# A change to a kernel

A Trainium2 kernel in raw Bass. Each change is traced through the code before it is run; then its result is given, and at the end why.

## The inputs

From the reference program:

~~~python
D_MODEL = 2048
BATCH = 1
SEQ = 256
DEPTH = 1
CHUNK = 64
D_MIX = D_MODEL
NORM_EPS = 1e-6
DSA_WIDTH = D_MIX // 2
DSA_HEAD_DIM = 128
DSA_HEADS = DSA_WIDTH // DSA_HEAD_DIM
IDX_HEADS = 16
IDX_DIM = 64
TOPK_MAX = 256
ROPE_THETA = 10000.0
RWKV_WIDTH = D_MIX - DSA_WIDTH
RWKV_HEAD_DIM = 64
RWKV_HEADS = RWKV_WIDTH // RWKV_HEAD_DIM
DECAY_LORA = 64
AICL_LORA = 64
GATE_LORA = 160
GN_EPS = 64e-5
N_GROUPS = 4
EXPERTS_PER_GROUP = 4
N_EXPERTS = N_GROUPS * EXPERTS_PER_GROUP
TOP_K_IN_GROUP = 2
D_EXPERT = 512
DSA_SPLITS = (DSA_WIDTH, DSA_WIDTH, DSA_WIDTH, IDX_HEADS * IDX_DIM, IDX_DIM, IDX_HEADS)
RWKV_SPLITS = (RWKV_WIDTH, DECAY_LORA, RWKV_WIDTH, RWKV_WIDTH, AICL_LORA, GATE_LORA)
DSA_COLS = sum(DSA_SPLITS)
RWKV_COLS = sum(RWKV_SPLITS)
IN_COLS = DSA_COLS + RWKV_COLS
A_HEADS = 8
A_EXPAND = 128
A_HEAD_V = 128
A_WIDTH = A_HEADS * A_EXPAND
A_CHUNK = 16
B_GROUPS = ((128, 1), (512, 4), (2048, 16))
B_HEADS_PER_GROUP = 4
B_HEAD_DIM = 64
C_WIDTH = 768
def setup_inputs(seed=0):
    out = dict(first_inputs(seed))
    for name, value in second_inputs(seed + 1).items():
        if name != "x":
            out[name + "_2"] = value
    return out
def setup_inputs(seed=0):
    import zlib
    import numpy as np
    out = dict(_drawn_inputs(seed))
    spreads = {}
    factors = {'q_gain': 7.277,
     'k_gain': 8.0,
     'k_k': 22.336,
     'k_a': 3.0,
     'ln_x_w': 6.824,
     'ln_x_b': 26.91,
     'b_route_group': 8.0,
     'b_route_expert': 29.315,
     'rel_bias_2': 49.662,
     'mix_norm_pre_2': 5.194,
     'mix_norm_post_2': 86.251,
     'b_gate_2': 37.926,
     'hgrn_norm_w_2': 53.989,
     'conv_b_2': 64.0,
     'conv_ln_g_2': 200.0,
     'conv_ln_b_2': 200.0,
     'mlp_norm_pre_2': 21.656,
     'mlp_norm_post_2': 88.651,
     'g_ffn': 4.797}
    for name, (base, spread) in spreads.items():
        noise = np.random.default_rng([zlib.crc32(name.encode()), seed]).standard_normal(out[name].shape)
        drawn = base * np.exp(spread * noise) if base else spread * noise
        out[name] = __import__('jax').numpy.asarray(drawn.astype(out[name].dtype))
    for name, factor in factors.items():
        out[name] = (out[name] * factor).astype(out[name].dtype)
    return out
~~~

## The kernel

This version passes the check below. Parts that the changes do not touch are left out, as marked.

~~~python
from contextlib import ExitStack
import numpy as np
import concourse.bass as bass
from concourse import mybir
F32 = mybir.dt.float32
F32R = mybir.dt.float32r
U32 = mybir.dt.uint32
ALU = mybir.AluOpType
ACT = mybir.ActivationFunctionType
AX = mybir.AxisListType
P = 128
D = 2048
S = 256
T = S // P
KT = D // P
RING = 8
FEW = 4
KC = 4
NB = 512
HD, NH = 128, 8
IH, ID = 16, 64
AW = NH * HD
RH, RN = 16, 64
TOPK = 64
QCH = 64
# ... lines 26 to 29 left out
W1 = IN1 // 24
NG, EPG = 4, 4
NE = NG * EPG
FE = 512
SLICES = 16
GH, GK = 8, 128
GW = GH * GK
BH, BD = 12, 64
# ... lines 38 to 40 left out
CT = CW // P
# ... lines 42 to 65 left out
        block = u // (2 * h) == w // (2 * h)
# ... lines 67 to 111 left out
        self.engine, self.sem, self.n = engine, sem, 0
# ... lines 113 to 122 left out
        self.loads, self.uses = [0] * RING, [0] * RING
    def packed(self, cols, slots):
        flat = self.buf[:].rearrange("p s k n -> p (s k n)")
        return flat[:, 0:slots * KC * cols].rearrange("p (s k n) -> p s k n", s=slots, n=cols)
    def load(self, sp, slot, src, k, cols=NB, view=None):
        sp.wait_ge(self.free[slot], k)
        dst = (self.buf if view is None else view)[:, slot, :, 0:cols]
        sp.dma_start(dst, src).then_inc(self.full[slot], 16)
    def first(self, sp, src, slots=RING, begin=0, view=None):
        for j in range(begin, slots):
            ap = src(0, j)
            self.load(sp, j, ap, self.loads[j] + 1, ap.shape[-1], view)
            self.loads[j] += 1
    def rest(self, sp, src, iters, body, slots=RING):
        per, base = body // slots, [n - 1 for n in self.loads]
        if iters > 1:
            with sp.Fori(0, iters - 1) as i:
                for j in range(slots, body + slots):
                    ap = src(i, j) if j < body else src(i + 1, j - body)
                    self.load(sp, j % slots, ap, i * per + (base[j % slots] + j // slots + 1), ap.shape[-1])
        for j in range(slots, body):
            ap = src(iters - 1, j)
            self.load(sp, j % slots, ap, base[j % slots] + (iters - 1) * per + j // slots + 1, ap.shape[-1])
        for n in range(slots):
            self.loads[n] = base[n] + iters * per
    def done(self, engine, j, i, body, slots=RING):
        engine.wait_ge(self.free[j % slots], i * (body // slots) + (self.uses[j % slots] + j // slots + 2))
    def used(self, iters, body, slots=RING):
        for n in range(slots):
            self.uses[n] += iters * body // slots
class Split:
    HALF = KC // 2
    def __init__(self, stage, ring, act, body, ready=None, slots=RING, width=NB, view=None):
        self.view = ring.buf if view is None else view
        self.ring, self.act, self.body, self.nc = ring, act, body, stage.chip.nc
        self.ready, self.slots = ready is not None, slots
        self.w = [stage.sb(f"w_{n}", [P, 4, self.HALF, width], F32R) for n in ("hi", "lo")]
        self.a = ready if self.ready else [stage.sb(f"a_{n}", [P, KT, S], F32R) for n in ("hi", "lo")]
# ... lines 161 to 165 left out
    def begin_scalar(self, sc, cols=lambda j: NB):
        for q in range(4):
            ks = slice(q * KC, (q + 1) * KC)
            self.nc.scalar.copy(self.a[0][:, ks], self.act[:, ks]).then_inc(self.act_hi, 1)
            if q < 2:
                self.hi(sc, q, 0, cols(q))
    def begin_vector(self, ve, cols=lambda j: NB):
        for q in range(4):
            ks = slice(q * KC, (q + 1) * KC)
            ve.wait_ge(self.act_hi, q + 1)
            self.nc.vector.tensor_tensor(self.a[1][:, ks], self.act[:, ks], self.a[0][:, ks].bitcast(F32),
                                         ALU.subtract).then_inc(self.act_lo, 1)
            if q < 2:
                self.lo(ve, q, 0, cols(q))
    def begin_tensor(self, pe):
        pe.sem_inc(self.half_used, 2)
# ... lines 182 to 189 left out
    def chunks(self, make, engine, i, first, last, cols=lambda j: NB):
        for j in range(first, last):
            make(engine, j, i, cols(j))
# ... lines 193 to 196 left out
    def done(self, engine, j, i=0):
        self.ring.done(engine, j, i, self.body, self.slots)
    def half_done(self, engine, j):
        engine.wait_ge(self.half_used, j + 3)
    def hi_half(self, sc, j, half, i, cols=NB):
        ring, slot = self.ring, j % self.slots
# ... lines 203 to 210 left out
    def hi(self, sc, j, i, cols=NB):
        for half in range(2):
            self.hi_half(sc, j, half, i, cols)
    def lo_half(self, ve, j, half, i, cols=NB):
# ... lines 215 to 218 left out
    def lo(self, ve, j, i, cols=NB):
        for half in range(2):
            self.lo_half(ve, j, half, i, cols)
    def use_half(self, pe, j, half, out, parts, k0, first, last, cols=NB, tiles=T, i=0):
# ... lines 223 to 233 left out
    def use(self, pe, j, i, out, parts, k0, first, last, cols=NB, tiles=T):
        if not self.ready:
            pe.wait_ge(self.act_lo, k0 // KC + 1)
        for half in range(2):
            self.use_half(pe, j, half, out, parts, k0, first and half == 0, last and half == 1, cols, tiles, i)
# ... lines 239 to 252 left out
def root(nc, x, y, asked, rooted):
    nc.scalar.wait_ge(asked, 1)
    nc.scalar.activation(y, x, ACT.Sqrt).then_inc(rooted, 1)
class Chip:
    def __init__(self, nc, ctx, dram):
        self.nc, self.dram = nc, dram
        self.psum = ctx.enter_context(nc.psum_tensor("psum", [P, 8, 512], F32))
        self.const = ctx.enter_context(nc.sbuf_tensor("const", [P, MAIN], F32))
        self.ring = Ring(nc, lambda n: ctx.enter_context(nc.semaphore(n)),
                         ctx.enter_context(nc.sbuf_tensor("ring", [P, RING, KC, NB], F32)))
        self.cols = ctx.enter_context(nc.sbuf_tensor("cols", [P, P], F32))
        self.warm = ctx.enter_context(nc.sbuf_tensor("warm", [P, 1], F32))
    def c(self, name):
        at, n = COL[name]
        return self.const[:, at:at + n]
    def warm_root(self):
        self.nc.scalar.activation(self.warm[:], self.c("ones")[:, 0:1], ACT.Sqrt)
class Stage:
    def __init__(self, chip, name):
        self.chip, self.name, self.ctx, self.sems = chip, name, ExitStack(), []
# ... lines 273 to 280 left out
    def sb(self, name, shape, dt=F32):
        return self.ctx.enter_context(self.chip.nc.sbuf_tensor(f"{self.name}_{name}", shape, dt))
    def sem(self, name):
        self.sems.append(self.chip.nc.alloc_semaphore(f"{self.name}_{name}"))
        return self.sems[-1]
    def steps(self, engine, name):
        return Steps(engine, self.sem(name))
CC = {}
# ... lines 289 to 294 left out
def load_parameters(chip, x, y, sums, zero, first_weights):
    nc, ring, d = chip.nc, chip.ring, chip.dram
    with Stage(chip, "par") as st:
        rows = st.sb("rows", [P, P])
        loaded, rows_in, turned, cleared = (st.sem(n) for n in ("loaded", "rows_in", "turned", "cleared"))
        x_in = [st.sem(f"x_in{t}") for t in range(T)]
        with nc.Block() as block:
            @block.sync
            def _(sp):
                src = d["x"][0].rearrange("(t p) n -> t p n", p=P)
                for t in range(T):
                    sp.dma_start(x[:, t], src[t]).then_inc(x_in[t], 16)
                ring.first(sp, first_weights, 3, 0, ring.packed(W1, FEW))
            @block.tensor
            def _(pe):
                for slot in range(RING):
                    pe.sem_inc(ring.free[slot], 1)
                pe.wait_ge(loaded, 16)
                pe.wait_ge(rows_in, 16 * len(CC))
                nc.tensor.transpose(chip.psum[:, 0, 0:NPAR], rows[0:NPAR, :],
                                    chip.c("ident")[0:NPAR, 0:NPAR]).then_inc(turned, 1)
            @block.vector
            def _(ve):
                nc.vector.memset(zero, 0.0).then_inc(cleared, 1)
                ve.wait_ge(turned, 1)
                nc.vector.tensor_copy(chip.cols[:, 0:NPAR], chip.psum[:, 0, 0:NPAR]).then_inc(cleared, 1)
            @block.scalar
            def _(sc):
                sc.dma_start(chip.const[:], d["consts"][:, 0:MAIN]).then_inc(loaded, 16)
# ... lines 324 to 328 left out
                sc.wait_ge(loaded, 16)
                chip.warm_root()
                for t in range(T):
                    sc.wait_ge(x_in[t], 16)
                    nc.scalar.activation(y[:, t], x[:, t], ACT.Square, accum_out=sums[:, t])
class Normed:
    def __init__(self, chip, st, x, y, sums, out, gain, shift=None):
        self.chip, self.x, self.y, self.sums, self.out, self.gain, self.shift = chip, x, y, sums, out, gain, shift
        self.mean, self.rs, self.tmp = (st.sb(f"n_{n}", [P, T]) for n in ("mean", "rs", "tmp"))
        self.dve, self.asked, self.rooted, self.scaled, self.turned, self.left, self.left2 = (
            st.sem(f"n_{n}") for n in ("dve", "asked", "rooted", "scaled", "turned", "left", "left2"))
        self.groups = KT // 2
    def bank(self, g):
        return self.chip.psum[:, 2 + g % 6]
    def root(self):
        root(self.chip.nc, self.mean[:], self.rs[:], self.asked, self.rooted)
# ... lines 345 to 354 left out
    def tensor(self, pe):
        nc = self.chip.nc
        for g in range(self.groups):
            pe.wait_ge(self.scaled, T * (g // 2 + 1))
            if g >= 6:
                pe.wait_ge((self.left, self.left2)[g % 2], (g - 6) // 2 + 1)
            turn(nc, pe, self.bank(g), self.chip.c("ident"),
                 [self.y[:, t, k * P:(k + 1) * P] for k in (2 * g, 2 * g + 1) for t in range(T)], self.turned)
# ... lines 363 to 395 left out
class Modulation:
    def __init__(self, chip, ctx):
        nc = chip.nc
        self.chip, self.used, self.loaded, self.left, self.start = chip, 0, 0, 0, 0
        self.row = ctx.enter_context(nc.sbuf_tensor("ada_row", [P, NB], F32))
        self.copied, self.stored = (ctx.enter_context(nc.semaphore(f"ada_{n}")) for n in ("copied", "stored"))
# ... lines 402 to 417 stand in the diff
        for j in range(self.SPARE):
# ... lines 419 to 446 stand in the diff
        self.loaded += RING
    def end(self, upto):
        ring, n = self.chip.ring, (upto - self.start) // RING
        ring.loads, ring.uses = [x + n - 1 for x in self.loads], [x + n for x in self.uses]
    def load(self, sp, upto):
        for j in range(self.loaded, upto):
            self.chip.ring.load(sp, j % RING, self.source(0, 0), self.loads[j % RING] + (j - self.start) // RING)
            self.loaded += 1
    def use(self, pe, n):
        ring, nc = self.chip.ring, self.chip.nc
        for j in range(self.used, self.used + n):
            part, k = divmod(j, KT)
            if k == 0 and part:
                pe.wait_ge(self.copied, part)
            pe.wait_ge(ring.full[j % RING], 16 * (self.uses[j % RING] + (j - self.start) // RING + 1))
# ... lines 462 to 464 left out
            mm.then_inc(ring.free[j % RING], 1)
        self.used += n
    def leave(self, sc):
        last = self.left * KT + KT - 1
        sc.wait_ge(self.chip.ring.free[last % RING], self.uses[last % RING] + (last - self.start) // RING + 2)
        self.row_out(sc)
    def row_out(self, sc):
        part, nc = self.left, self.chip.nc
        if part:
            sc.wait_ge(self.stored, 16 * part)
        nc.scalar.copy(self.row[:], self.bank(part)).then_inc(self.copied, 1)
        sc.wait_ge(self.copied, part + 1)
        to = self.chip.dram["mod"][0, part * D:(part + 1) * D].rearrange("(b n) -> b n", n=NB)
        sc.dma_start(to, self.row[0:P:32]).then_inc(self.stored, 16)
        self.left += 1
def row(ap):
    return ap.partition_broadcast(P).rearrange("p a n -> p (a n)")
def rwkv(chip, mixT, ada, next_weights):
    nc, d, bank = chip.nc, chip.dram, chip.psum
# ... lines 484 to 493 left out
    with Stage(chip, "rw") as st:
# ... lines 495 to 499 left out
        bonus, norm, stat, newton = (st.sb(n, [P, T, RH]) for n in ("bonus", "norm", "stat", "newton"))
        lam = st.sb("lam", [P, Q, 2 * T])
        mask = lambda n: masks[:, COL[n][0] - RW0:COL[n][0] - RW0 + H]
        part = lambda i, n=1: pool_[:, 2048 * i:2048 * (i + n)]
# ... lines 504 to 518 left out
        flat = lambda a: a.rearrange("p t n -> p (t n)")
# ... lines 520 to 528 left out
        (small_in, ups_in, gup_in, k_in, rows_in, r_in, rk_in, masks_in, v_in, dve, pool_dve, ones_in, mixed, small,
         turned, made, sig, asked, rooted, cum, gate_left, lam_made, exps, act, ready) = (st.sem(n) for n in (
# ... lines 531 to 540 left out
        with nc.Block() as block:
            @block.sync
            def _(sp):
# ... lines 544 to 558 left out
                sp.dma_start(cur[:, :, R0:R0 + AW], at(1, 0, AW)).then_inc(r_in, 16)
                sp.dma_start(prev[:, :, R0:R0 + AW], at(0, 0, AW)).then_inc(r_in, 16)
# ... lines 561 to 566 stand in the diff
                step = Steps(po, pool_dve)
                nc.gpsimd.memset(low[LW:LW + 1, 0:2], 1.0).then_inc(ones_in, 1)
# ... lines 569 to 579 left out
            def _(ve):
# ... lines 581 to 596 left out
                ve.sem_inc(asked, 1)
                ve.wait_ge(r_in, 48)
                shift(R0, AW)
                ve.wait_ge(rooted, 1)
# ... lines 601 to 678 left out
            def _(sc):
# ... lines 680 to 685 left out
                for j, dst in enumerate((sig_w, rate)):
                    for t in range(T):
# ... lines 688 to 698 stand in the diff
                c4 = bank[:, 0:4].rearrange("p (t b) n -> p t b n", t=T)
                two = lambda a: a.rearrange("p t (b n) -> p t b n", b=2)
                nc.scalar.activation(tmp, tmp, ACT.Exp).then_inc(act, 1)
                for dst, sign in ((fall, -1.0), (grow[:], 1.0)):
# ... lines 703 to 713 stand in the diff
                sc.dma_start(mu_v[:], mu_of(2 * AW + LW, AW)).then_inc(v_in, 16)
# ... lines 715 to 724 left out
                for c in range(2 * T):
# ... lines 726 to 728 left out
                    nc.scalar.copy(y[sp_, t].rearrange("p (q h c) -> p h q c", h=2, c=RN),
# ... lines 730 to 736 stand in the diff
                        mm = nc.tensor.transpose(bank[0:n, j, t * P:(t + 1) * P], cur[:, t, at_:at_ + n], chip.c("ident"))
# ... lines 738 to 758 left out
                for t in range(T):
# ... lines 760 to 764 left out
                    for b in range(2):
                        n = slice(b * 512, (b + 1) * 512)
# ... lines 767 to 773 stand in the diff
                                              sig_w[:, t, q * P:(q + 1) * P], chip.c("decay_all"), start=True, stop=True)
                mm.then_inc(lam_made, 1)
                ada.use(pe, 8)
                pe.wait_ge(lam_made, 2)
                pe.wait_ge(gate_left, 2)
                for f in range(16):
                    a, i = divmod(f, 4)
                    x = (kk[:], rate[:], r, k)[a]
# ... lines 782 to 787 stand in the diff
                    for j in range(4):
                        q, t = 2 * i + j // 2, j % 2
# ... lines 790 to 800 stand in the diff
                        for cp in range(2):
# ... lines 802 to 930 left out
        rows_in, dve, asked, rooted, ready, turned, left = (
            st.sem(n) for n in ("rows_in4", "dve4", "asked4", "rooted4", "ready4", "turned4", "left4"))
        with nc.Block() as block:
            @block.sync
# ... lines 935 to 942 stand in the diff
                step = Steps(ve, dve)
                step(nc.vector.tensor_reduce(stat[:], heads(y), AX.X, ALU.add))
                step(nc.vector.tensor_scalar(stat[:], stat[:], 1.0 / RN, None, ALU.mult))
                step(nc.vector.tensor_tensor(heads(y), heads(y), over(stat[:], 3, RN), ALU.subtract))
                step(nc.vector.tensor_tensor(sq[:], y, y, ALU.mult))
                step(nc.vector.tensor_reduce(stat[:], heads(sq[:]), AX.X, ALU.add))
# ... lines 949 to 951 left out
                step(nc.vector.tensor_tensor(heads(y), heads(y), over(norm[:], 3, RN), ALU.mult))
# ... lines 953 to 956 left out
                step(nc.vector.tensor_tensor(sq[:], y, gate[:], ALU.mult))
# ... lines 958 to 964 stand in the diff
                        kt, t = 2 * g + q // T, q % T
                        mm = nc.tensor.transpose(bank[:, g, q * P:(q + 1) * P], sq[:, t, kt * P:(kt + 1) * P], chip.c("ident"))
                    mm.then_inc(turned, 1)
# ... lines 968 to 1020 stand in the diff
    def __init__(self, chip, st):
        self.d = chip.dram
        self.w, self.b = st.sb("w", [P, KT, NG + NE]), st.sb("b", [P, NG + NE])
        self.masks = st.sb("masks", [P, NCONST - RT0])
        self.w_in, self.b_in, self.masks_in = (st.sem(n) for n in ("w_in", "b_in", "masks_in"))
    def load(self, sp):
        w, b, d = self.w, self.b, self.d
        sp.dma_start(w[:, :, 0:NG], d["w_route_group"][0].rearrange("(k p) n -> p k n", p=P)).then_inc(self.w_in, 16)
        sp.dma_start(w[:, :, NG:], d["w_route_expert"][0].rearrange("(k p) n -> p k n", p=P)).then_inc(self.w_in, 16)
        sp.dma_start(b[:, 0:NG], row(d["b_route_group"])).then_inc(self.b_in, 16)
        sp.dma_start(b[:, NG:], row(d["b_route_expert"])).then_inc(self.b_in, 16)
        sp.dma_start(self.masks[:], d["consts"][:, RT0:NCONST]).then_inc(self.masks_in, 16)
def normed_parts(chip, name, x, y, parts, gain, ada, inputs):
    nc, bank = chip.nc, chip.psum
    with Stage(chip, name) as st:
        mean, scale, tmp = st.sb("mean", [P, T]), st.sb("scale", [P, T]), st.sb("tmp", [P, T])
        summed, dve, asked, rooted, scaled, turned, hi_made, lo_made = (
            st.sem(n) for n in ("summed", "dve", "asked", "rooted", "scaled", "turned", "hi_made", "lo_made"))
        groups = KT // 2
        src = lambda k: bank[:, k // 2 % 4, k % 2 * S:(k % 2 + 1) * S]
        with nc.Block() as block:
            @block.sync
            def _(sp):
                inputs.load(sp)
                ada.load(sp, 96)
            @block.scalar
            def _(sc):
                for t in range(T):
                    nc.scalar.activation(y[:, t], x[:, t], ACT.Square, accum_out=mean[:, t:t + 1]).then_inc(summed, 1)
                root(nc, mean[:], scale[:], asked, rooted)
                for g in range(groups):
                    sc.wait_ge(turned, g + 1)
                    for k in (2 * g, 2 * g + 1):
                        ins = nc.scalar.activation(parts[0][:, k], src(k), ACT.Identity, scale=gain[:, k:k + 1])
                    ins.then_inc(hi_made, 1)
# ... lines 1056 to 1070 left out
            def _(pe):
                ada.use(pe, 8)
                pe.wait_ge(scaled, T)
                for g in range(groups):
                    if g >= 4:
                        pe.wait_ge(lo_made, g - 3)
                    for q in range(2 * T):
                        k, t = 2 * g + q // T, q % T
                        mm = nc.tensor.transpose(bank[:, g % 4, q * P:(q + 1) * P], y[:, t, k * P:(k + 1) * P],
                                                 chip.c("ident"))
                    mm.then_inc(turned, 1)
class Routing:
    def __init__(self, ctx, nc):
        sb = lambda n, s, dt=F32: ctx.enter_context(nc.sbuf_tensor(f"rt_{n}", s, dt))
        self.parts = [sb(f"a_{n}", [P, KT, S], F32R) for n in ("hi", "lo")]
        self.slot_parts = [sb(f"s_{n}", [P, KT, SLOTS], F32R) for n in ("hi", "lo")]
# ... lines 1087 to 1102 left out
def route(chip, y, rt, back, gain, ada, inputs, source):
    nc, d, bank = chip.nc, chip.dram, chip.psum
    N = NG + NE
    with Stage(chip, "route") as st:
        w, b, masks, w_in, b_in, masks_in = inputs.w, inputs.b, inputs.masks, inputs.w_in, inputs.b_in, inputs.masks_in
        w_parts = [st.sb(f"w_{n}", [P, KT, N], F32R) for n in ("hi", "lo")]
# ... lines 1109 to 1119 left out
        (w_hi, w_lo, made, copied, turned, dve, gone, exps, picked, counted, slotted, weighed,
         backs, gathered, hi_made, lo_made) = (
            st.sem(n) for n in ("w_hi", "w_lo", "made", "copied", "turned", "dve", "shifted",
# ... lines 1123 to 1127 left out
        spare = (5, 6, 7, 0)
        gather = lambda k: bank[:, spare[k % 4], 0:SLOTS]
        with nc.Block() as block:
            @block.sync
            def _(sp):
                sp.wait_ge(ordered, 1)
                chip.ring.first(sp, expert_chunk(sp, rt, source))
            @block.tensor
            def _(pe):
# ... lines 1137 to 1142 left out
                pe.wait_ge(copied, 1)
# ... lines 1144 to 1157 left out
                pe.wait_ge(ada.copied, 6)
# ... lines 1159 to 1278 left out
    nc, ring, bank, d = chip.nc, chip.ring, chip.psum, chip.dram
    n_up, one = 8, 12
    last = len(ROUNDS) - 1
    body = len(ROUNDS) * one
    base = lambda s: n_up + s * one
    rank = lambda s: ROUNDS[s][0]
    tiles = lambda s: T if rank(s) == 0 else 1
# ... lines 1286 to 1289 left out
        split = Split(st, ring, None, body, ready=rt.parts)
        heT = [st.sb(f"heT_{n}", [P, KC, S], F32R) for n in ("hi", "lo")]
# ... lines 1292 to 1303 left out
        flat = lambda k: bank[:, 4 + k].rearrange("p (k s) -> p k s", k=2)
# ... lines 1305 to 1307 left out
            def _(sp):
                chunk = expert_chunk(sp, rt, source)
                sp.wait_ge(ada.stored, 16 * 6)
                sp.dma_start(mod_rows, d["mod"][0:1].rearrange("a (r p) -> (a r) p", p=P)).then_inc(mod_in, 16)
                sp.dma_start(mod_bias, d["b_ada_2"].rearrange("a (r p) -> (a r) p", p=P)).then_inc(mod_in, 16)
                ring.rest(sp, chunk, 1, body)
                ring.first(sp, next_weights, FEW)
# ... lines 1315 to 1472 left out
    nc, ring, bank, d = chip.nc, chip.ring, chip.psum, chip.dram
    flat = act[:].rearrange("p (t k) s -> p t (k s)", t=T)
# ... lines 1475 to 1478 left out
    body, last = one * per, SLICES - 1
    rounds, left = divmod(last, per)
    pair = lambda b: 4 if b % 2 == 0 else 6
    base = lambda e: n_up + e * one
    at = lambda i, e, step, first: i * (per * step) + (e * step + first)
    with Stage(chip, "mlp") as st:
        split = Split(st, ring, act, body)
        n_sums = st.sb("n_sums", [P, T, 2])
        norm = Normed(chip, st, x, out, n_sums[:], act, gain, shift)
# ... lines 1488 to 1492 left out
        heT = [st.sb(f"heT_{n}", [P, KC, S], F32R) for n in ("hi", "lo")]
# ... lines 1494 to 1497 left out
        rows_in, dve, squared, asked, rooted, summed, stored = (
            st.sem(n) for n in ("rows_in", "dve", "squared", "asked", "rooted", "summed", "stored"))
# ... lines 1500 to 1673 left out
        mm = nc.tensor.transpose(bank[:, q * P:(q + 1) * P], x, ident)
# ... lines 1675 to 1677 left out
class Ticks:
    def __init__(self, *parts):
        self.now, self.parts = 0, [[part, next(part)] for part in parts]
    def __call__(self):
        for item in self.parts:
            while item[1] is not None and item[1] <= self.now:
                item[1] = next(item[0], None)
        self.now += 1
    def rest(self):
        while any(due is not None for _, due in self.parts):
            self()
# ... lines 1689 to 1701 left out
        self.chip = chip
# ... lines 1703 to 1717 left out
    def tensor(self, pe):
        yield 4
        pe.wait_ge(self.wide, 1)
        for h in range(BH):
            yield 4 + h
            if h >= 4:
                pe.wait_ge(self.vecs, h - 3)
            self.chip.nc.tensor.matmul(self.chip.psum[:, 4 + h % 4, 0:BVEC], self.tabw[:, h], self.hot[:, h // BGH],
                                       start=True, stop=True).then_inc(self.made, 1)
# ... lines 1727 to 1742 left out
        self.chip, self.start, self.stored = chip, start, stored
# ... lines 1744 to 1755 left out
        self.end = start + self.TAPS + 2 * CK
# ... lines 1757 to 1767 left out
        chip, nc, bank = self.chip, self.chip.nc, self.chip.psum
# ... lines 1769 to 1788 left out
        nc, bank = self.chip.nc, self.chip.psum
# ... lines 1790 to 1804 left out
        nc, bank, acc, step = self.chip.nc, self.chip.psum, self.acc, Steps(ve, self.dve)
# ... lines 1806 to 1812 left out
        n, done = step.n, CT // 2
# ... lines 1814 to 1850 left out
        self.chip, self.yT, self.start, self.stored = chip, yT, start, stored
# ... lines 1852 to 1865 left out
        self.stat, self.rs, self.nt = (tiled(rooms.flat(small + n * T * GH, T * GH), GH) for n in range(3))
# ... lines 1867 to 1874 left out
        self.after = start + self.FIRST + self.EACH * self.LEVELS
# ... lines 1876 to 1885 left out
        part = lambda j: d["proj2"][:, j * GW:(j + 1) * GW].rearrange("(t p) n -> p t n", p=P)
# ... lines 1887 to 1898 left out
        nc, bank = self.chip.nc, self.chip.psum
        for g, (src, _) in enumerate(self.turns):
# ... lines 1901 to 1941 left out
        nc, bank, step = self.chip.nc, self.chip.psum, Steps(sc, self.act)
# ... lines 1943 to 1950 left out
        for g, (_, dst) in enumerate(self.turns):
# ... lines 1952 to 1993 left out
        nc, bank, step = self.chip.nc, self.chip.psum, Steps(ve, self.dve)
# ... lines 1995 to 2088 left out
        self.chip, self.yT, self.start, self.stored = chip, yT, start, stored
# ... lines 2090 to 2109 left out
        part = lambda j: d["proj2"][:, 4 * GW + j * BW:4 * GW + (j + 1) * BW].rearrange("(t p) n -> p t n", p=P)
# ... lines 2111 to 2121 left out
        chip, nc, bank, n3 = self.chip, self.chip.nc, self.chip.psum, len(GROUPS)
# ... lines 2123 to 2125 left out
        for g, (src, _) in enumerate(self.turns):
# ... lines 2127 to 2171 left out
        nc, bank, n3 = self.chip.nc, self.chip.psum, len(GROUPS)
# ... lines 2173 to 2242 left out
def second_mixers(chip, x1, yT, gain, shift, sums, squares, weights, next_weights):
# ... lines 2244 to 2250 left out
    with Stage(chip, "mx") as st:
# ... lines 2252 to 2257 left out
        rooms.work = early.enter_context(nc.sbuf_tensor("mx_work", [P, n_work], F32))
# ... lines 2259 to 2446 left out
                def leave(b):
                    split.done(ve, (WO0 + b) * KC + KC - 1)
                    at = slice(b * NB, (b + 1) * NB)
                    for t in range(T):
                        nc.vector.tensor_tensor(mg.merged[:, t, at], bank[:, of_span(b % 3).start + t], mg.row[:, at],
                                                ALU.mult).then_inc(mg.left, 1)
# ... lines 2453 to 2506 left out
class SparseAttention:
    A, B, C, E = 46, 68, 104, 156
# ... lines 2509 to 2649 left out
    def scalar(self, sc):
# ... lines 2651 to 2653 left out
        def leave(g):
            sc.wait_ge(self.turned, g + 1 if g < IH // 4 else g + 2)
            nc.scalar.copy(self.turn_of(g)[1], wide(4 + g % 3)).then_inc(self.left, 1)
# ... lines 2657 to 2694 left out
        for m in range(len(self.pairs) + 2):
# ... lines 2696 to 2711 left out
            if 1 <= m <= len(self.pairs):
# ... lines 2713 to 2717 left out
                dst = self.probT[:, (m - 1) % 2].rearrange("p (j k) n -> p j k n", j=2)[:, :, 0:t + 1]
                nc.scalar.copy(dst, src).then_inc(self.pt_left, 1)
# ... lines 2720 to 2735 left out
    def vector(self, ve):
# ... lines 2737 to 2740 left out
        tick = self.A
# ... lines 2742 to 2768 left out
        def admit(t):
            for c in range(2):
                lo, adm = c * QCH, (2 * t + c + 1) * QCH
# ... lines 2772 to 2793 left out
        tick = self.C + 12
# ... lines 2795 to 2813 left out
        for m in range(len(self.pairs) + 1):
# ... lines 2815 to 2822 left out
            if m < len(self.pairs):
# ... lines 2824 to 2829 left out
                step(nc.vector.scalar_tensor_tensor(x, src, HD ** -0.5, over(self.barred[:, t, 0:keys(t)], 1, 2),
# ... lines 2831 to 2837 stand in the diff
    rows = dst[first_row:first_row + S].rearrange("(t p) (b n) -> b p t n", p=P, n=W1)
    pair = lambda n: slice(n % 2 * T, n % 2 * T + T)
    tiles = lambda a: a.rearrange("p (t n) -> p t n", t=T)
    flat = ring.buf[:].rearrange("p s k n -> p (s k n)")
    with Stage(chip, "in1") as st:
        split = Split(st, ring, actT, body, slots=FEW, width=W1, view=ring.packed(W1, FEW))
        norm = Normed(chip, st, tiles(pool[:, 0:T * D]), tiles(pool[:, T * D:]), sums, actT, gain)
        out = st.sb("out", [P, 2, T, W1])
        evicted, zeroed, conditioned = (st.sem(n) for n in ("evicted", "zeroed", "conditioned"))
        stored = [st.sem(f"stored{n}") for n in range(2)]
        def in_dram(engine, n):
            for q in range(2):
# ... lines 2850 to 2856 stand in the diff
                tick = Ticks(da.sync(sp), ada.spare_sync(sp))
                sp.dma_start(d["proj1"][0:1, DSA_COLS:IN1], qkT[0:1, 0:RW_COLS]).then_inc(zeroed, 16)
                ring.first(sp, weights, FEW, 3, split.view)
                for j in range(body):
                    tick()
                    m = j + FEW
                    if m < body:
                        ring.load(sp, m % FEW, weights(0, m), ring.loads[m % FEW] + m // FEW, W1, split.view)
                    tick()
                tick.rest()
                for n in range(FEW):
                    ring.loads[n] += body // FEW - 1
# ... lines 2869 to 2880 stand in the diff
                    n, c = divmod(j, KC)
# ... lines 2882 to 2891 left out
            def _(sc):
                tick = Ticks(da.scalar(sc), ada.spare_scalar(sc))
# ... lines 2894 to 2901 left out
                nc.scalar.activation(chip.cols[:, at:at + n], chip.cols[:, at:at + n], ACT.Silu).then_inc(conditioned, 1)
                for j in range(body):
                    n, c = divmod(j, KC)
                    for half in range(2):
# ... lines 2906 to 2909 left out
                        if c == KC - 1 and half == 1:
# ... lines 2911 to 2913 left out
                            nc.scalar.copy(out[:, n % 2], bank[:, pair(n), 0:W1]).then_inc(evicted, 1)
# ... lines 2915 to 2918 left out
            def _(ve):
                tick = Ticks(da.vector(ve))
                norm.factors(ve)
                for q in range(KC):
                    norm.scale(q)
                norm.parts_lo(ve, split, lambda: split.lo(ve, 0, 0, W1), lambda: split.lo(ve, 1, 0, W1))
                for j in range(body):
                    for half in range(2):
                        if j + 2 < body:
                            split.lo_half(ve, j + 2, half, 0, W1)
# ... lines 2929 to 2935 stand in the diff
    up = d["w_e_up"][0].rearrange("e (c k p) n -> e c p k n", p=P, k=KC)
# ... lines 2937 to 2968 left out
def program(nc, d):
    src = load_order(d)
    with ExitStack() as ctx:
        chip = Chip(nc, ctx, d)
        gain = lambda n: chip.cols[:, CC[n][0]:CC[n][0] + KT]
        actT = ctx.enter_context(nc.sbuf_tensor("actT", [P, KT, S], F32))
        ada = Modulation(chip, ctx)
        with Stage(chip, "pro") as st:
# ... lines 2977 to 2987 stand in the diff
        with ExitStack() as moe:
            rt = Routing(moe, nc)
            y = actT[:].rearrange("p (t k) s -> p t (k s)", t=T)
            with Stage(chip, "rin") as rin:
                inputs = RouteInputs(chip, rin)
                normed_parts(chip, "norm_ffn", x1, y, rt.parts, gain("g_ffn"), ada, inputs)
                he, sums = y[:, 0, 0:T * FE].rearrange("p (t n) -> p t n", t=T), y[:, 1]
# ... lines 2995 to 3012 left out
def declare(nc, arrays):
# ... lines 3014 to 3016 left out
    d["proj1"] = nc.dram_tensor("proj1", (S + 1, IN1), F32, kind="Internal").ap()
# ... lines 3018 to 3037 left out
~~~

## The check

Each version is built for the chip and then run in the instruction-level simulator with its race detector on. The run must end, and the outputs must be finite and agree with the reference within bounds. A version can fail by a data race, a semaphore race, a deadlock, NaN or inf, wrong values, a read of memory that it has not written, or a refusal by the build. The simulator fills memory that was never written with NaN and refuses most reads of bytes that still belong to an earlier tile.

## Change 1, to the kernel above

~~~diff
--- before.py
+++ after.py
@@ -402,16 +402,15 @@
         at = CC["c_2"][0]
         self.c = lambda k: chip.cols[:, at + k:at + k + 1].broadcast_to([P, 32])
         self.bank = lambda part: chip.psum[:, 7]
-    def source_next(self, i, j):
-        return self.source(i, self.SPARE + j)
     def source(self, i, j):
         part, k = divmod(self.loaded + j, KT)
         w = self.chip.dram["w_ada_2"][0]
         return w[k * P:(k + 1) * P, part * D:(part + 1) * D].rearrange("p (b n) -> p b n", n=NB)
     SPARE = 48
-    def spares(self, st, tiles, conditioned):
-        self.tiles, self.conditioned = tiles, conditioned
+    def spares(self, st, tiles):
+        self.tiles = tiles
         self.filled, self.spent = [st.sem(f"filled{n}") for n in range(2)], st.sem("spent")
+        self.base = self.used
     def spare_tick(self, j):
         return 9 + 15 * j // 4
     def spare_sync(self, sp):
@@ -419,28 +418,31 @@
             yield max(0, self.spare_tick(j - 2) + 1)
             if j >= 2:
                 sp.wait_ge(self.spent, j - 1)
-            sp.dma_start(self.tiles[j % 2], self.source(0, j)).then_inc(self.filled[j % 2], 16)
-    def spare_tensor(self, pe):
-        nc = self.chip.nc
+            self.spare_load(sp, j)
+    def spare_load(self, sp, j):
+        sp.dma_start(self.tiles[j % 2], self.source(0, j)).then_inc(self.filled[j % 2], 16)
+    def spare_use(self, pe, j):
+        nc, (part, k) = self.chip.nc, divmod(self.base + j, KT)
+        if k == 0 and part:
+            pe.wait_ge(self.copied, part)
+        pe.wait_ge(self.filled[j % 2], 16 * (j // 2 + 1))
+        for b in range(4):
+            mm = nc.tensor.matmul(self.bank(part)[32 * b:32 * b + 32], self.c(k), self.tiles[j % 2][:, b],
+                                  start=(k == 0), stop=(k == KT - 1))
+        mm.then_inc(self.spent, 1)
+    def spare_tensor(self, pe, conditioned):
         for j in range(self.SPARE):
-            part, k = divmod(j, KT)
             yield self.spare_tick(j)
             if j == 0:
-                pe.wait_ge(self.conditioned, 1)
-            if k == 0 and part:
-                pe.wait_ge(self.copied, part)
-            pe.wait_ge(self.filled[j % 2], 16 * (j // 2 + 1))
-            for b in range(4):
-                mm = nc.tensor.matmul(self.bank(part)[32 * b:32 * b + 32], self.c(k), self.tiles[j % 2][:, b],
-                                      start=(k == 0), stop=(k == KT - 1))
-            mm.then_inc(self.spent, 1)
+                pe.wait_ge(conditioned, 1)
+            self.spare_use(pe, j)
     def spare_scalar(self, sc):
         for part in range(self.SPARE // KT):
             yield self.spare_tick(part * KT + KT - 1) + 1
             sc.wait_ge(self.spent, part * KT + KT)
             self.row_out(sc)
-    def spared(self):
-        self.used = self.loaded = self.SPARE
+    def spared(self, n):
+        self.used = self.loaded = self.base + n
     def begin(self):
         ring = self.chip.ring
         self.loads, self.uses, self.start = list(ring.loads), list(ring.uses), self.loaded
@@ -561,6 +563,8 @@
                 sp.dma_start(mu[:, R0:R0 + AW], mu_of(0, AW)).then_inc(r_in, 16)
                 sp.dma_start(rows[:, 2], row(d["r_k"].rearrange("a h c -> a (h c)"))).then_inc(rk_in, 16)
                 sp.dma_start(masks[:], d["consts"][:, RW0:HG0]).then_inc(masks_in, 16)
+                chip.ring.first(sp, ada.source)
+                ada.begin()
                 ada.load(sp, 72)
             @block.gpsimd
             def _(po):
@@ -688,11 +692,11 @@
                         sc.wait_ge(made, 2 * j + t + 1)
                         nc.scalar.activation(dst[:, t].rearrange("p (b n) -> p b n", b=2),
                                              bank[:, 4:6] if j else bank[:, 2 * t:2 * t + 2], ACT.Sigmoid).then_inc(sig, 1)
+                root(nc, stat[:], norm[:], asked, rooted)
                 for t in range(T):
                     sc.wait_ge(made, 5 + t)
                     nc.scalar.copy(gate[:, t].rearrange("p (b n) -> p b n", b=2),
                                    bank[:, 4:6]).then_inc(gate_left, 1)
-                root(nc, stat[:], norm[:], asked, rooted)
                 sc.wait_ge(lam_made, 1)
                 nc.scalar.activation(lam[:].rearrange("p h c -> p (h c)"), bank[:, 6, 0:Q * 2 * T], ACT.Exp).then_inc(lam_made, 1)
                 sc.wait_ge(exps, 1)
@@ -703,11 +707,11 @@
                     for t in range(T):
                         ins = nc.scalar.activation(two(dst)[:, t], c4[:, t], ACT.Exp, scale=sign)
                     ins.then_inc(act, 1)
-                ada.leave(sc)
                 for f in range(12):
                     sc.wait_ge(xT_turned, f + 1)
                     nc.scalar.copy((aT, bT, rT)[f // 4][:, f % 4 * 2:f % 4 * 2 + 2],
                                    bank[:, 4 + f % 3].rearrange("p (k s) -> p k s", k=2)).then_inc(xT_act, 1)
+                ada.leave(sc)
                 sc.wait_ge(prod, 10)
                 sc.dma_start(tall(v), at(1, 2 * AW + LW, AW)).then_inc(v_in, 16)
                 sc.dma_start(tall(v_prev), at(0, 2 * AW + LW, AW)).then_inc(v_in, 16)
@@ -730,7 +734,6 @@
                                    bank[sp_, b:b + 2].rearrange("p h (q c) -> p h q c", c=RN)).then_inc(yo_left, 1)
             @block.tensor
             def _(pe):
-                ada.use(pe, 4)
                 pe.wait_ge(small, 2)
                 for j, (at_, n) in enumerate(((W0, LW), (A0, LA), (G0, P), (G0 + P, LG - P))):
                     for t in range(T):
@@ -767,7 +770,6 @@
                         nc.tensor.matmul(bank[:, 4 + b], low[:, 2, tt], gup[:, n], start=True, stop=False)
                         mm = nc.tensor.matmul(bank[:, 4 + b], low[0:LG - P, 3, tt], gup2[:, n], start=False, stop=True)
                     mm.then_inc(made, 1)
-                    ada.use(pe, 2)
                 for t in range(T):
                     for q in range(Q):
                         mm = nc.tensor.matmul(bank[:, 6, q * 2 * T + 2 * t:q * 2 * T + 2 * t + 2],
@@ -782,6 +784,7 @@
                     if i == 0:
                         pe.wait_ge(ready, a + 1)
                     if f == 15:
+                        ada.use(pe, 4)
                         pe.wait_ge(xT_dve, 1)
                     elif f >= 3:
                         pe.wait_ge(xT_act, f - 2)
@@ -790,11 +793,13 @@
                         mm = nc.tensor.transpose(bank[:, 4 + f % 3, j * P:(j + 1) * P], x[:, t, q * P:(q + 1) * P],
                                                  chip.c("ident"))
                     mm.then_inc(xT_turned, 1)
+                ada.use(pe, 4)
                 pe.wait_ge(xT_act, 12)
                 pe.wait_ge(xT_dve, 4)
-                pe.wait_ge(ada.copied, 4)
                 for f in range(8):
                     t, qh, kind = f // 4, f // 2 % 2, f % 2
+                    if f == 3:
+                        pe.wait_ge(ada.copied, 4)
                     if f >= 4:
                         pe.wait_ge(masked, f - 3)
                     for q in range(4 * qh, 4 * qh + 4):
@@ -935,8 +940,7 @@
             def _(sp):
                 sp.dma_start(lnr[:, 0], row(d["ln_x_w"])).then_inc(rows_in, 16)
                 sp.dma_start(lnr[:, 1], row(d["ln_x_b"])).then_inc(rows_in, 16)
-                ada.load(sp, 80)
-                ada.end(80)
+                ada.end(72)
                 chip.ring.first(sp, next_weights)
             @block.vector
             def _(ve):
@@ -958,7 +962,7 @@
                 ve.sem_inc(ready, 1)
             @block.tensor
             def _(pe):
-                ada.use(pe, 16)
+                ada.use(pe, 8)
                 pe.wait_ge(ready, 1)
                 for g in range(4):
                     for q in range(4):
@@ -968,53 +972,57 @@
             @block.scalar
             def _(sc):
                 root(nc, stat[:], norm[:], asked, rooted)
-                ada.leave(sc)
                 for g in range(4):
                     sc.wait_ge(turned, g + 1)
                     nc.scalar.copy(mixT[:, NH + 2 * g:NH + 2 * g + 2], bank[:, g].rearrange("p (k s) -> p k s", k=2)).then_inc(left, 1)
-def square_product(chip, st, act, weights, next_weights, load, begin, leave):
-    ring, bank = chip.ring, chip.psum
+def mix_output(chip, mixT, x1, ada, weights, next_weights):
+    nc, d, ring, bank = chip.nc, chip.dram, chip.ring, chip.psum
     body = KT // KC * (D // NB)
-    left = st.sem("left")
-    split = Split(st, ring, act, body)
     pair = lambda b: slice((b % 2) * T, (b % 2) * T + T)
-    with chip.nc.Block() as block:
-        @block.sync
-        def _(sp):
-            load(sp)
-            ring.rest(sp, weights, 1, body)
-            if next_weights is not None:
+    spare, begin = KT // 2, 3
+    with Stage(chip, "wout") as st:
+        x_in, left = st.sem("x_in"), st.sem("left")
+        split = Split(st, ring, mixT, body)
+        ada.spares(st, [st.sb(f"spare{n}", [P, 4, NB])[:] for n in range(2)])
+        with nc.Block() as block:
+            @block.sync
+            def _(sp):
+                sp.dma_start(x1[:], d["x"][0].rearrange("(t p) n -> p t n", p=P)).then_inc(x_in, 16)
+                for j in range(2):
+                    ada.spare_load(sp, j)
+                ring.rest(sp, weights, 1, body)
+                for j in range(2, spare):
+                    sp.wait_ge(ada.spent, j - 1)
+                    ada.spare_load(sp, j)
+                ada.spared(spare)
                 ring.first(sp, next_weights)
-        @block.tensor
-        def _(pe):
-            split.begin_tensor(pe)
-            for j in range(body):
-                b, c = divmod(j, KC)
-                if c == 0 and b >= 2:
-                    pe.wait_ge(left, b - 1)
-                split.use(pe, j, 0, lambda t, b=b: bank[:, pair(b).start + t], split.parts,
-                          c * KC, c == 0, c == KC - 1)
-        @block.scalar
-        def _(sc):
-            split.begin_scalar(sc)
-            split.chunks(split.hi, sc, 0, 2, body)
-        @block.vector
-        def _(ve):
-            split.begin_vector(ve)
-            begin(ve)
-            for b in range(D // NB):
-                split.chunks(split.lo, ve, 0, b * KC + 2, min(b * KC + KC + 2, body))
-                ring.done(ve, b * KC + KC - 1, 0, body)
-                leave(slice(b * NB, (b + 1) * NB), bank[:, pair(b)]).then_inc(left, 1)
-    ring.used(1, body)
-def mix_output(chip, mixT, x1, weights, next_weights):
-    nc, d = chip.nc, chip.dram
-    with Stage(chip, "wout") as st:
-        x_in = st.sem("x_in")
-        def load_x(sp):
-            sp.dma_start(x1[:], d["x"][0].rearrange("(t p) n -> p t n", p=P)).then_inc(x_in, 16)
-        square_product(chip, st, mixT, weights, next_weights, load_x, lambda ve: ve.wait_ge(x_in, 16),
-                       lambda n, pair: nc.vector.tensor_tensor(x1[:, :, n], x1[:, :, n], pair, ALU.add))
+            @block.tensor
+            def _(pe):
+                split.begin_tensor(pe)
+                for j in range(body):
+                    b, c = divmod(j, KC)
+                    if c == 0 and b >= 2:
+                        pe.wait_ge(left, b - 1)
+                    split.use(pe, j, 0, lambda t, b=b: bank[:, pair(b).start + t], split.parts,
+                              c * KC, c == 0, c == KC - 1)
+                    if begin <= j < begin + spare:
+                        ada.spare_use(pe, j - begin)
+            @block.scalar
+            def _(sc):
+                split.begin_scalar(sc)
+                split.chunks(split.hi, sc, 0, 2, body)
+                sc.wait_ge(ada.spent, spare)
+                ada.row_out(sc)
+            @block.vector
+            def _(ve):
+                split.begin_vector(ve)
+                ve.wait_ge(x_in, 16)
+                for b in range(D // NB):
+                    split.chunks(split.lo, ve, 0, b * KC + 2, min(b * KC + KC + 2, body))
+                    ring.done(ve, b * KC + KC - 1, 0, body)
+                    n = slice(b * NB, (b + 1) * NB)
+                    nc.vector.tensor_tensor(x1[:, :, n], x1[:, :, n], bank[:, pair(b)], ALU.add).then_inc(left, 1)
+        ring.used(1, body)
 CAP, AT = (0, P, 86, 64), (0, 0, P, P + 86)
 SLOTS = AT[3] + CAP[3]
 class RouteInputs:
@@ -2831,7 +2839,7 @@
                                                     ALU.mult, ALU.add))
                 nc.vector.tensor_reduce(self.most[:, m % 4], x, AX.X, ALU.max, negate=True).then_inc(self.masked, 1)
 BLOCKS1 = [9, 10, 11, 12, 13] + list(range(9)) + list(range(14, 24))
-def first_stream(chip, pool, sums, qkT, actT, gain, weights, dst, first_row, ada, next_weights):
+def first_stream(chip, pool, sums, qkT, actT, gain, weights, dst, first_row, ada):
     nc, ring, d, bank = chip.nc, chip.ring, chip.dram, chip.psum
     blocks = len(BLOCKS1)
     body = blocks * KC
@@ -2850,7 +2858,7 @@
                 engine.wait_ge(stored[q], 16 * ((n + 1 - q) // 2))
         da = SparseAttention(chip, st, pool, flat[:, FEW * KC * NB:], qkT, actT, in_dram)
         ada.spares(st, (st.sb("spare", [P, 4, NB])[:],
-                        flat[:, FEW * KC * W1:FEW * KC * W1 + 4 * NB].rearrange("p (b n) -> p b n", n=NB)), conditioned)
+                        flat[:, FEW * KC * W1:FEW * KC * W1 + 4 * NB].rearrange("p (b n) -> p b n", n=NB)))
         with nc.Block() as block:
             @block.sync
             def _(sp):
@@ -2869,12 +2877,11 @@
                     split.done(sp, body - FEW + n)
                 sp.wait_ge(ada.spent, ada.SPARE)
                 sp.wait_ge(da.ov_left, len(da.pairs))
-                ring.first(sp, next_weights)
                 sp.wait_ge(zeroed, 16)
                 in_dram(sp, blocks)
             @block.tensor
             def _(pe):
-                tick = Ticks(da.tensor(pe), ada.spare_tensor(pe))
+                tick = Ticks(da.tensor(pe), ada.spare_tensor(pe, conditioned))
                 split.begin_tensor(pe)
                 norm.tensor(pe)
                 for j in range(body):
@@ -2929,7 +2936,7 @@
                         tick()
                 tick.rest()
         ring.used(1, body, FEW)
-        ada.spared()
+        ada.spared(ada.SPARE)
 def load_order(d):
     win, wout = weight_blocks(d["w_in"][0], W1), weight_blocks(d["w_out"][0], NB)
     gate = d["w_e_gate"][0].rearrange("e (c k p) n -> e c p k n", p=P, k=KC)
@@ -2977,11 +2984,10 @@
             pool, qkT, sums0 = st.sb("pool", [P, 2 * T * D]), st.sb("qkT", [P, 2 * NH * S]), st.sb("sums", [P, T, 1])
             tiles = lambda n: pool[:, n * T * D:(n + 1) * T * D].rearrange("p (t n) -> p t n", t=T)
             load_parameters(chip, tiles(0), tiles(1), sums0, qkT[0:1, 0:RW_COLS], src["win"])
-            first_stream(chip, pool, sums0[:], qkT, actT, gain("g_mix"), src["win"], d["proj1"], 1, ada, ada.source_next)
-        ada.begin()
+            first_stream(chip, pool, sums0[:], qkT, actT, gain("g_mix"), src["win"], d["proj1"], 1, ada)
         rwkv(chip, actT, ada, src["wout"])
         x1 = ctx.enter_context(nc.sbuf_tensor("x1", [P, T, D], F32))
-        mix_output(chip, actT, x1, src["wout"], ada.source)
+        mix_output(chip, actT, x1, ada, src["wout"], ada.source)
         ada.begin()
         modc = ctx.enter_context(nc.sbuf_tensor("modc", [P, 6 * KT], F32))
         squares = ctx.enter_context(nc.sbuf_tensor("squares", [P, T, D // NB], F32))
~~~

### Trace

1. Hunks, in order.
 - `Modulation`: `source_next` goes. `spares` loses `conditioned` and gains `self.base = self.used`. `spare_load` and `spare_use` are split out; `spared(n)` sets `base + n`. These touch `filled`, `spent`, the two spare tiles and PSUM bank 7.
 - `rwkv` sync: `ring.first(sp, ada.source)` and `ada.begin()` now come before `ada.load(sp, 72)`.
 - `rwkv` scalar: `root` goes ahead of the gate copies; `ada.leave` goes after the 12 evictions.
 - `rwkv` tensor: uses 4 + 2·2 become 4 at f == 15 and 4 after the loop. The `copied` 4 wait moves to f == 3.
 - The last `rwkv` block: `end(72)`, `use 8`, no `leave`.
 - `square_product` is folded into `mix_output`, with 8 spare chunks beside 16 ring chunks.
 - `first_stream`: no prefetch, and `conditioned` is passed to `spare_tensor`.
 - `program`: `ada.begin()` after `first_stream` is gone; the calls are adapted.

2. Chunk counts. The first stream ends with `used = loaded = 0 + 48`. In `rwkv`, `source(0, j)` gives chunks 48..55, and `begin` sets start = 48 and loaded = 56. `load(72)` then issues 56..71. The first block uses 8 + 4 + 4 = 16 chunks (48..63, part 3) and the last block uses 8 (64..71, first half of part 4). `end(72)` gives n = 3: `loads` is x + 2 and `uses` is x + 3, which is three loads per slot with the first already in x. The counts agree.

3. Does the prefetch at the start of `rwkv` overwrite live bytes? `first_stream` still has sync wait on `split.done`, `ada.spent` 48 and `da.ov_left` before the block ends, and `load` waits on `free[slot]`. Nothing new is exposed.

4. Moved `ada.leave`. It waits on `free[7]` for chunk 63: uses + (63 − 48)//8 + 2 = uses + 3, which is the initial 1 plus two uses. Tensor issues 56..59 inside f == 15 and 60..63 after the loop. Scalar has only its 12 evictions before `leave`; f = 3..14 wait for `xT_act` f − 2, at most 12, so these do not wait on `leave`. Tensor reaches the `copied` wait at f == 3 after its own uses, so no cycle forms.

5. Could f = 0..2 of the product loop write bank 7 before `row_out` copies it? `pe.wait_ge(masked, f - 3)` from f = 4 fits a rotation of four bank pairs, with bank 7 first at f = 3. The bank expression itself is left out, so this rests on that count.

6. `root` before the gate copies waits for `asked`, which vector raises before `shift(R0, AW)`. Whether vector first needs `gate_left` lies in omitted lines; the printed lines show no such wait.

7. `mix_output` indices. `base` = 72 and `loaded` = 72, so the loads are 72..79. `spared(8)` runs while sync is traced and makes loaded 80, so `ring.first(sp, ada.source)` takes 80..87. `spare_use` goes by `base`, so the change does not disturb it. First k is 8 with `start=False`, continuing the sum in bank 7 left by 64..71; the split writes banks 0..3 only. `row_out` is part 4 with `stored` ≥ 64. The values come out as wanted.

8. Spare tiles add 16 KiB per partition. Ring 64, `actT` 16, `x1` 16, split `w` 32, `a` 32, row 2 and spares 16 make about 178 KiB before `const`, whose size is in omitted lines. No refusal is shown.

9. Can sync and tensor in `mix_output` wait on each other? Sync issues in this order: x, spare 0, spare 1, all of `ring.rest(sp, weights, 1, body)`, and only then `for j in range(2, spare)`. With body = 4·4 = 16 and RING = 8, `rest` issues chunks 8..15. Chunk j waits for `free[j % 8]` ≥ `base + j // 8 + 1`, one more use than the previously loaded chunk requires. So chunk 14 waits for chunk 6 to be used and chunk 15 for chunk 7.

10. Tensor by hand:
 - j = 0..2: use only.
 - j = 3: use 3, then spare 0 waits `filled[0]` ≥ 16, which is met.
 - j = 4: use 4, then spare 1 waits `filled[1]` ≥ 16, which is met.
 - j = 5: use 5, then spare 2 waits `filled[0]` ≥ 16·(2//2 + 1) = 32.
 The second increment of `filled[0]` comes from `spare_load(sp, 2)`, which sits behind `ring.rest` on sync.

11. Sync at that point: uses 0..5 let chunks 8..13 go. Chunk 14 waits for `free[6]`, raised when chunk 6 is used. Tensor uses chunk 6 at j = 6, after the spare 2 wait. Sync waits for chunk 6, tensor waits for spare 2.

12. Is `free` raised by tensor, or by the engines that convert the weights? The body of `use_half` is omitted. But vector's only wait before reading PSUM is `ring.done(ve, b * KC + KC - 1, 0, body)`, on `free`; to order that read after the matmuls, `free` must mark tensor's completion. `Modulation.use` likewise raises it from the matmul. Were it raised by conversion, chunks 6 and 7 could be converted after chunks 4 and 5 and the cycle would open; the PSUM read argues against that.

13. Does another engine break the cycle? Scalar and vector only convert; neither issues `spare_load`. Both waits sit in straight order on their own sequencers, and the Trainium skill's overview says each engine has its own instruction stream, synchronised only by semaphores. Prefetch depth does not help, because 8 slots stop at chunk 13 until chunk 6 is used.

14. Weighing. The counts, bank 7 and the `rwkv` moves hold as far as printed. The cycle in step 11 does not depend on timing: spare 2 is needed after use 5, but its load is issued only after uses 6 and 7. The forecast is a deadlock in `mix_output`, with the one reservation of step 12.

Verdict before the run: it deadlocks (chance of passing: 6 in 100).

### Result

The version deadlocked.

~~~text
DeadlockException: Deadlock detected!
simulate(): machine quiescent with 35 timeline(s) still parked — deadlock:
  core 0 I-7851: parked on SemWait { wait: SyncWait { sync_type: semaphore, id: 114, ant_name: Some("slot6_free"), wait_mode: sem_ge_imm, wait_value: Some(5), wait_reg: None }, receive_overhead_ns: 0 }
  core 0 I-8058: parked on SemWait { wait: SyncWait { sync_type: semaphore, id: 232, ant_name: Some("wout_filled0"), wait_mode: sem_ge_imm, wait_value: Some(32), wait_reg: None }, receive_overhead_ns: 29 }
  core 0 I-8407: parked on SemWait { wait: SyncWait { sync_type: semaphore, id: 229, ant_name: Some("wout_half_used"), wait_mode: sem_ge_imm, wait_value: Some(9), wait_reg: None }, receive_overhead_ns: 8 }
  core 0 I-8496: parked on SemWait { wait: SyncWait { sync_type: semaphore, id: 227, ant_name: Some("wout_hi_done"), wait_mode: sem_ge_imm, wait_value: Some(17), wait_reg: None }, receive_overhead_ns: 7 }
[cut]
~~~

## Trying a fix

Steps 10 and 11 name this fault: `wout_filled0` at 32 is tensor's wait for spare 2, and `slot6_free` at 5 is sync's wait for chunk 6 (initial 1, three `rwkv` uses, one here). Spare 2 must come after use 7, which `begin` sets; the message is cut.

~~~diff
--- before.py
+++ after.py
@@ -980,5 +980,5 @@
     body = KT // KC * (D // NB)
     pair = lambda b: slice((b % 2) * T, (b % 2) * T + T)
-    spare, begin = KT // 2, 3
+    spare, begin = KT // 2, 5
     with Stage(chip, "wout") as st:
         x_in, left = st.sem("x_in"), st.sem("left")
~~~

Spare 2 is now wanted at j = 7, after chunk 7 is used, so sync can issue chunks 14 and 15 and reach `spare_load(sp, 2)`, whose wait for `spent` 1 is met at j = 5. Spare 7 falls at j = 12, inside `body` = 16, and no space is added. The remaining risk is a later fault that the deadlock hid, in `row_out` of part 4 or in the stages after it; the counts 72, 80 and 96 agree, so this weighs little. Chance of passing: 88 in 100.

The patched version passed the check.

The patched version passed, which confirms the cause and that no second fault showed; it was not run on a chip. The patch cures the cycle with no added wait. It moves the eight spare uses from beside chunks 3 to 10 to beside chunks 5 to 12. "Spare 2 must come after use 7" holds only for sync's unchanged order: `ring.rest` before `for j in range(2, spare)` could be mended instead by interleaving. With `begin` at 4 the cycle would return.

## Why change 1 failed

A sequencer stuck on a wait cannot issue a load placed behind it. This comes from the code and from the Trainium skill's overview: each engine has its own stream, synchronised only by semaphores. Before the change, `square_product` had, apart from sync's load of `x`, issued ahead of `ring.rest`, only ring chunks on both streams, in one order, and the `Modulation` chunks 72..79 ran in `rwkv`'s last block. A chip would hang as well (not run).

The trace in hindsight. The forecast was right; steps 10 and 11 decided it.

Three loose claims did not affect the result. Step 4: "Scalar has only its 12 evictions before `leave`" omits printed earlier work, such as `sc.wait_ge(exps, 1)` and the Exp activations. Step 12: "vector's only wait before reading PSUM" omits `ve.wait_ge(x_in, 16)`. Step 13: "Scalar and vector only convert" omits scalar's `row_out` and vector's add into `x1`.

Steps 5, 6, 8 and 12 rested on left-out lines. The deadlock closes step 12's doubt, since the cycle did not open. Execution reached `mix_output`, so no earlier block deadlocked in that run. The patched version, which passed, covers steps 5, 6 and 8 under the check.

To carry over. When a second stream of loads joins a ring on one issuing queue, list that queue's order and the consumer's order side by side. For each load, check that the waits ahead of it need only consumer steps that precede its own use.
